# A change to a kernel

A Trainium2 kernel in raw Bass. Each change is traced through the code before it is run; then its result is given, and at the end why.

## The inputs

From the reference program:

~~~python
D_MODEL = 2048
BATCH = 1
SEQ = 256
DEPTH = 1
HEAD_DIM = 128
N_SB_HEADS = 8
N_DSA_HEADS = 8
N_IDX_HEADS = 16
IDX_DIM = 64
ROPE_THETA = 500000.0
ROPE_DIM = HEAD_DIM // 4
IDX_ROPE_DIM = IDX_DIM // 4
MAX_TOPK = 256
D_FF = 5632
CONV_WIDTH = 3
Q_BLOCK = 128
EPS = 1e-6
SB_W = N_SB_HEADS * HEAD_DIM
DSA_W = N_DSA_HEADS * HEAD_DIM
IDX_QW = N_IDX_HEADS * IDX_DIM
IN_SPLITS = (SB_W, SB_W, SB_W, DSA_W, DSA_W, DSA_W, IDX_QW, IDX_DIM, N_IDX_HEADS, D_MODEL, D_MODEL)
IN_COLS = sum(IN_SPLITS)
IN_OFFSETS = tuple(int(v) for v in np.cumsum(IN_SPLITS)[:-1])
kernel_name = "hybrid_stickbreak_dsa_convffn"
_drawn_inputs = setup_inputs
def setup_inputs(seed: int = 0) -> dict:
    key = jax.random.key(seed)
    ks = jax.random.split(key, 13)
    f32 = jnp.float32
    x = jax.random.normal(ks[0], (BATCH, SEQ, D_MODEL), f32)
    positions = jnp.broadcast_to(jnp.arange(SEQ, dtype=jnp.int32), (BATCH, SEQ))
    attn_norm_g = 1.0 + 0.02 * jax.random.normal(ks[1], (D_MODEL,), f32)
    w_in = jax.random.normal(ks[2], (D_MODEL, IN_COLS), f32) * D_MODEL ** -0.5
    q_norm_g = 1.0 + 0.02 * jax.random.normal(ks[3], (HEAD_DIM,), f32)
    k_norm_g = 1.0 + 0.02 * jax.random.normal(ks[4], (HEAD_DIM,), f32)
    w_branch = jax.random.normal(ks[5], (SB_W + DSA_W, D_MODEL), f32) * SB_W ** -0.5
    w_out = jax.random.normal(ks[6], (D_MODEL, D_MODEL), f32) * D_MODEL ** -0.5
    ffn_norm_g = 1.0 + 0.02 * jax.random.normal(ks[7], (D_MODEL,), f32)
    w_up = jax.random.normal(ks[8], (D_MODEL, 2 * D_FF), f32) * D_MODEL ** -0.5
    conv_w = jax.random.normal(ks[9], (CONV_WIDTH, 2 * D_FF), f32) * CONV_WIDTH ** -0.5
    conv_b = 0.01 * jax.random.normal(ks[10], (2 * D_FF,), f32)
    w_down = jax.random.normal(ks[11], (D_FF, D_MODEL), f32) * D_FF ** -0.5
    return {"x": x, "positions": positions, "attn_norm_g": attn_norm_g, "w_in": w_in,
            "q_norm_g": q_norm_g, "k_norm_g": k_norm_g, "w_branch": w_branch, "w_out": w_out,
            "ffn_norm_g": ffn_norm_g, "w_up": w_up, "conv_w": conv_w, "conv_b": conv_b,
            "w_down": w_down}
def setup_inputs(seed=0):
    import zlib
    import numpy as np
    out = dict(_drawn_inputs(seed))
    spreads = {}
    factors = {'attn_norm_g': 3.152, 'q_norm_g': 8.0, 'k_norm_g': 8.0, 'ffn_norm_g': 3.947, 'conv_b': 8.0}
    for name, (base, spread) in spreads.items():
        noise = np.random.default_rng([zlib.crc32(name.encode()), seed]).standard_normal(out[name].shape)
        drawn = base * np.exp(spread * noise) if base else spread * noise
        out[name] = __import__('jax').numpy.asarray(drawn.astype(out[name].dtype))
    for name, factor in factors.items():
        out[name] = (out[name] * factor).astype(out[name].dtype)
    return out
~~~

## The kernel

This version passes the check below. Parts that the changes do not touch are left out, as marked.

~~~python
import math
import numpy as np
import concourse.bass as bass
from concourse import mybir
from contextlib import ExitStack
def hybrid_layer(nc, x, positions, attn_norm_g, w_in, q_norm_g, k_norm_g, w_branch, w_out,
                 ffn_norm_g, w_up, conv_w, conv_b, w_down, out):
    f32 = mybir.dt.float32
    f32r = mybir.dt.float32r
    i32 = mybir.dt.int32
    ACT = mybir.ActivationFunctionType
    ALU = mybir.AluOpType
    AX = mybir.AxisListType
    ds = bass.ds
    P = 128
    S, D = x.shape[1], x.shape[2]
    TH = S // P
    KT = D // P
    HD = 128
    NH = 8
    NI, ID = 16, 64
    FF = w_down.shape[0]
    FT = FF // P
    TOPK = min(256, S // 4)
    EPS = 1e-6
    SCALE = HD ** -0.5
    IDX_SCALE = ID ** -0.5 * NI ** -0.5
    HALF = HD // 4 // 2
    IHALF = ID // 4 // 2
    GRP = 512
    CK = 2
    CPG = KT // CK
    BLOCK = 2 * GRP
    SLOTS = 4
    AHEAD = 3
    NB = 5
    TAIL_AT = 7 * BLOCK
    TAIL = ID + NI
    TAIL_CK = 4
    GATE_AT = TAIL_AT + TAIL
    KEYS = P + S
    C_ROWS = KT // TAIL_CK
    C_HEADS = C_ROWS + NB * 2 * CPG
    C_GATES = C_HEADS + 4 * CPG
    C_BRANCH = C_GATES + 8 * CPG
    C_OUT = C_BRANCH + 4 * CPG
    C_UP = C_OUT + 4 * CPG
    NU = FF // GRP
    C_DOWN = C_UP + NU * 2 * CPG
    for first in (C_ROWS, C_HEADS, C_GATES, C_BRANCH, C_OUT, C_UP, C_DOWN):
        assert first % SLOTS == 0
    NONCAUSAL, TAKEN, MASKED = -1e38, -3e38, -1e30
    ROUND = 1.5 * 2.0 ** 23
    TWO_PI_A, TWO_PI_B = 6.28125, 0.00193500518798828125
    TWO_PI_C = 2 * math.pi - TWO_PI_A - TWO_PI_B
    SIN_MAX = 3.1415925
    FREQS = [float(np.float32(500000.0) ** np.float32(-i / HALF)) for i in range(HALF)]
    ctx = ExitStack()
    with ctx:
        KB = 1024
        ARENA = 206 * KB
        arena = ctx.enter_context(nc.sbuf_tensor("arena", [P, ARENA // 4], f32))
        base = nc.lookup_mloc(arena).addr
        def at(name, shape, offset, dtype=f32):
            assert offset + 4 * int(np.prod(shape)) <= ARENA
            return nc.alloc_sbuf_tensor_at(name, [P, *shape], dtype, offset=base + offset)
        def sem(name):
            return ctx.enter_context(nc.semaphore(name))
# ... lines 69 to 72 left out
        xn = at("xn", [TH, D], 72 * KB)
# ... lines 74 to 112 left out
        rstd2 = at("rstd2", [TH], Z0 + 96)
        top = at("top", [2], Z0 + 128)
        ntop = at("ntop", [2], Z0 + 160)
        psum_e = at("psum_e", [2], Z0 + 192)
        pinv = at("pinv", [2], Z0 + 224)
        sb_scale = at("sb_scale", [1], Z0 + 256)
        ikT = at("ikT", [2, S], 104 * KB)
        iq = at("iq", [TH, 4, ID], 106 * KB)
        iqT = at("iqT", [2, S], 108 * KB)
        relu = [at(f"relu{i}", [2, KEYS], (110 + 3 * i) * KB) for i in range(2)]
        rot_i = at("rot_i", [2, TH, 4, 2 * IHALF], 116 * KB)
        tailT = at("tailT", [S], 125 * KB)
        rows_in = at("rows_in", [6, P], 118 * KB)
        freq = at("freq", [HALF], 121 * KB)
        ang = at("ang", [2, TH, HALF], 121 * KB + 256)
# ... lines 128 to 155 left out
        banks = [ctx.enter_context(nc.psum_tensor(f"bank{i}", [P, 512], f32)) for i in range(8)]
        A, B = banks[:4], banks[4:]
# ... lines 158 to 175 left out
        sin_done = sem("sin_done")
        cos_set = sem("cos_set")
        ss_done = sem("ss_done")
        var_done = sem("var_done")
        inv_done = sem("inv_done")
        rstd_done = sem("rstd_done")
        xn_done = sem("xn_done")
        params_T = sem("params_T")
        params_done = sem("params_done")
        xT_full = sem("xT_full")
        xT_hi = sem("xT_hi")
        xT_lo = sem("xT_lo")
        tailT_half = sem("tailT_half")
# ... lines 189 to 192 left out
        wix_done = sem("wix_done")
        kix_a = sem("kix_a")
        kix_b = sem("kix_b")
        kix_done = sem("kix_done")
        kixT_full = sem("kixT_full")
        ikT_zero = sem("ikT_zero")
        ikT_done = sem("ikT_done")
        score_zero = sem("score_zero")
        iq_rot = sem("iq_rot")
        iq_done = sem("iq_done")
        iqT_full = sem("iqT_full")
        iqT_done = sem("iqT_done")
        sc_full = sem("sc_full")
# ... lines 206 to 285 left out
        def wait_alone(engine, semaphore, value):
            engine.wait_ge(semaphore, value)
            engine.sem_inc(passed, 1)
        def prime(engine, *semaphores):
            for s in semaphores:
                engine.sem_inc(s, 1)
        def wait_full(engine, full, group, count, bank, end):
            if bank < count - 1:
                engine.wait_ge(full, (count - 1) * group + bank + 1)
            else:
                engine.wait_ge(w_used, end)
        @block.sync
        def _(sp):
            def load(slot, dst, src):
                sp.dma_start(dst, src).then_inc(w_landed[slot], 16)
            def load_group(c0, w, step, col, n=CPG, width=GRP, per=CK):
                for j in range(n):
                    wait_alone(sp, lo_done, c0 + j - AHEAD + step)
                    rows = w[j * per * P:(j + 1) * per * P, ds(col, width)]
                    load(j % SLOTS, raw[j % SLOTS][:, :].rearrange("p (k c) -> p k c", k=per),
                         rows.rearrange("(k p) c -> p k c", p=P))
# ... lines 307 to 341 left out
        def _(act):
            def split(c0, step=0, slots=1, width=2 * GRP):
                s = c0 % SLOTS
                act.wait_ge(w_landed[s], 16 * (c0 // SLOTS + 1) + 16 * slots * step)
                if c0 >= SLOTS:
                    act.wait_ge(w_used, c0 - SLOTS + 1 + SLOTS * slots * step)
                act.activation(hi[s][:, 0:width], raw[s][:, 0:width], ACT.Copy)\
                    .then_inc(hi_done, 1)
            def norm_rstd(k):
                act.wait_ge(inv_done, k + 1)
                act.activation(rstd2[:, :], inv2[:, :], ACT.Sqrt).then_inc(rstd_done, 1)
            def transposed_hi(dst, gain, k, kts):
                for kt in kts:
                    act.wait_ge(xT_full, k * KT + kt + 1)
                    act.activation(dst[:, kt, 0:S], B[kt % 4][:, 0:S], ACT.Copy,
                                   scale=params[:, gain + kt:gain + kt + 1]).then_inc(xT_hi, 1)
            prime(act, relu_done)
            for t in range(TH):
# ... lines 360 to 371 left out
                    act.activation(junk[:, t, half * BLOCK:(half + 1) * BLOCK],
                                   y[:, t, half * BLOCK:(half + 1) * BLOCK], ACT.Square,
                                   accum_out=ss[:, t, half:half + 1]).then_inc(ss_done, 1)
            act.wait_ge(params_T, 1)
            act.activation(params[:, :], B[3][:, 0:2 * KT + 8 * FT], ACT.Copy)\
                .then_inc(params_done, 1)
            norm_rstd(0)
            act.wait_ge(rstd_done, 1)
            act.activation(xn[:, 1, 0:GRP], y[:, 1, 0:GRP], ACT.Copy, scale=rstd2[:, 1:2])\
                .then_inc(xn_done, 1)
            split(0, width=TAIL_CK * TAIL)
            act.wait_ge(params_done, 1)
            for c in range(C_ROWS):
                if c + 1 < C_ROWS:
                    split(c + 1, width=TAIL_CK * TAIL)
                transposed_hi(hT, 0, 0, range(TAIL_CK * c, TAIL_CK * (c + 1)))
            for c in range(C_ROWS, C_ROWS + AHEAD):
                split(c)
            act.wait_ge(w_used, C_ROWS)
            act.activation(tailT[0:TAIL, :], A[2][0:TAIL, S:2 * S], ACT.Copy)\
                .then_inc(tailT_half, 1)
            act.wait_ge(angle_done, 1)
            act.activation(trig[:, :, :, :], ang[:, :, :, :], ACT.Sin).then_inc(sin_done, 1)
            def rows_body(b, index):
                for g in range(2):
                    for j in range(CPG):
                        split(C_ROWS + AHEAD + g * CPG + j, b, 2 * CPG // SLOTS)
                        if not index:
                            if (g, j) == (0, 3):
                                act.wait_ge(tail_full, 1)
                                act.activation(tail[:, :, :], B[1][:, 0:TH * TAIL]
                                               .rearrange("p (t c) -> p t c", t=TH),
                                               ACT.Copy).then_inc(tok_done, TH)
                            if (g, j) == (1, 4):
                                act.wait_ge(kixT_full, 1)
                                act.wait_ge(ikT_zero, 1)
                                for h in range(2):
                                    rows = slice(h * ID, (h + 1) * ID)
                                    act.activation(ikT[rows, h, :], B[0][rows, 0:S], ACT.Copy)\
                                        .then_inc(ikT_done, 1)
                            continue
                        if g == 0 and j == 5:
                            act.wait_ge(iqT_full, 1 + b)
                            act.activation(iqT[:, :, :], B[0][:, :], ACT.Copy)\
                                .then_inc(iqT_done, 1)
                        if g == 1 and j in (1, 5):
                            pair = j // 4
                            at0, at1 = (B[1], B[2]) if pair == 0 else (B[3], B[0])
                            act.wait_ge(sc_full, 4 * (b - 1) + 2 * pair + 1)
                            act.activation(relu[pair][:, :, 0:P],
                                           at0[:, 0:2 * P].rearrange("p (h k) -> p h k", h=2),
                                           ACT.Relu).then_inc(relu_done, 1)
                            act.wait_ge(sc_full, 4 * (b - 1) + 2 * pair + 2)
                            act.activation(relu[pair][:, :, P:KEYS],
                                           at1[:, :].rearrange("p (h k) -> p h k", h=2),
                                           ACT.Relu).then_inc(relu_done, 1)
                    for t in range(TH):
                        wait_full(act, tok_full, 2 * b + g, TH, t,
                                  C_ROWS + CPG * (g + 1) + 2 * CPG * b)
                        act.activation(tok[:, ds(NB - 1 - b, 1), t, g * GRP:(g + 1) * GRP],
                                       A[2 * g + t][:, :].unsqueeze(1), ACT.Copy)\
                            .then_inc(tok_done, 1)
# ... lines 434 to 436 left out
            def column_halves(full, done, bank, dst, group, end, tiles=range(4)):
                for ct in tiles:
                    wait_full(act, full, group, 4, ct, end)
                    act.activation(dst[ct][:, :], bank[ct][:, S:2 * S], ACT.Copy).then_inc(done, 1)
            def heads_body(qk, half):
                i = 2 * qk + half
# ... lines 443 to 453 left out
                for r in range(2):
                    act.wait_ge(qn_T, 2 * i + r + 1)
                    act.activation(qkT[:, ds(NH + 2 * i, 2), r * S:(r + 1) * S],
                                   B[r][:, :].rearrange("p (h s) -> p h s", h=2),
                                   ACT.Copy).then_inc(qkT_done, 1)
            act.wait_ge(tok_done, 2 + 4 * NB)
            with act.Fori(0, 2) as qk:
                with act.Fori(0, 2) as half:
                    heads_body(qk, half)
            def gates_body(h):
# ... lines 464 to 489 left out
                for full, done, bank, at_head in ((sb_full, sb_hi, B[2], h),
                                                  (ds_full, ds_hi, B[3], NH + h)):
                    act.wait_ge(full, 1 + h + 1)
                    act.activation(oT[:, ds(at_head, 1), 0:S], bank[:, 0:S].unsqueeze(1),
                                   ACT.Copy).then_inc(done, 1)
            with act.Fori(0, NH) as h:
                gates_body(h)
            def merged_hi(n, ct):
                act.wait_ge(mix_done, 4 * n + ct + 1)
                act.activation(mT[:, ds(4 * n + ct, 1), 0:S], br[0][ct][:, :].unsqueeze(1),
                               ACT.Copy).then_inc(mT_hi, 1)
            def branch_body(n, before):
                for j in range(CPG):
# ... lines 503 to 541 left out
            def gate_half(n, ct):
                wait_full(act, col_full, 16 + n, 4, ct, C_UP + CPG + 2 * CPG * n)
                act.activation(u[0][ct][:, 2:S + 2], A[ct][:, S:2 * S], ACT.Copy)\
                    .then_inc(part_done, 1)
            def val_half(n, ct):
                wait_full(act, bcol_full, 4 + n, 4, ct, C_UP + 2 * CPG + 2 * CPG * n)
                act.activation(u[1][ct][:, 2:S + 2], B[ct][:, S:2 * S], ACT.Copy)\
                    .then_inc(bpart_done, 1)
            def gate_silu(n, ct):
                e = 4 * n + ct
                act.wait_ge(gate_w0, e + 1)
                act.activation(silu[ct][:, :], conv[0][ct % 2][:, :], ACT.Silu,
                               bias=params[:, ds(2 * KT + 3 * 2 * FT + e, 1)])\
                    .then_inc(silu_done, 1)
            def ff_hi(n, ct):
                e = 4 * n + ct
                act.wait_ge(act_done, e + 1)
                act.activation(ffT[:, ds(e, 1), 0:S], conv[1][ct % 2][:, :].unsqueeze(1),
                               ACT.Copy).then_inc(ffT_hi, 1)
            def up_step(n, j):
                if j < 4:
                    val_half(n - 1, j)
                if j in (3, 5, 7, 9):
                    ff_hi(n - 1, (j - 3) // 2)
            def gate_step(n, j):
                if j < 4:
                    gate_half(n, j)
                if j in (3, 5, 7):
                    gate_silu(n, (j - 3) // 2)
                if j == 7:
                    gate_silu(n, 3)
            def up_body(n, before):
                for j in range(2 * CPG):
# ... lines 575 to 581 left out
                    elif j == 7:
                        act.wait_ge(rms_full, 1)
                        act.activation(rms_row[:, :], B[0][:, 0:S], ACT.Copy).then_inc(rms_done, 1)
                    if j >= CPG:
                        gate_step(n, j - CPG)
# ... lines 587 to 589 left out
            LAST = 3 * SLOTS
# ... lines 591 to 600 left out
        def _(dve):
            def split(c0, step=0, slots=1, width=2 * GRP):
                s = c0 % SLOTS
                dve.wait_ge(hi_done, c0 + 1 + SLOTS * slots * step)
                dve.tensor_tensor(lo[s][:, 0:width], raw[s][:, 0:width],
                                  hi[s][:, 0:width].bitcast(f32), ALU.subtract)\
                    .then_inc(lo_done, 1)
            def norm_piece(p, halves):
                cols = slice(p * GRP, (p + 1) * GRP)
                for t in halves:
                    dve.tensor_scalar(xn[:, t, cols], y[:, t, cols], rstd2[:, t:t + 1], None,
                                      ALU.mult).then_inc(xn_done, 1)
            def mean_squares(k, parts):
                dve.wait_ge(ss_done, 2 * TH + 4 * TH * k)
                dve.tensor_reduce(var2[:, :], ss[:, :, 0:parts], AX.X, ALU.add)\
                    .then_inc(var_done, 1)
                dve.wait_ge(var_done, 2 * k + 1)
                dve.tensor_scalar(var2[:, :], var2[:, :], 1.0 / D, EPS, ALU.mult, ALU.add)\
                    .then_inc(var_done, 1)
                dve.wait_ge(var_done, 2 * k + 2)
                dve.reciprocal(inv2[:, :], var2[:, :]).then_inc(inv_done, 1)
            def transposed_lo(dst, gain, k, kts):
                for kt in kts:
                    dve.wait_ge(xT_hi, k * KT + kt + 1)
                    dve.scalar_tensor_tensor(
                        dst[:, kt, S:2 * S], B[kt % 4][:, 0:S],
                        params[:, gain + kt:gain + kt + 1], dst[:, kt, 0:S].bitcast(f32),
                        ALU.mult, ALU.subtract).then_inc(xT_lo, 1)
            prime(dve, score_add, taken_done, sb_done, ds_done)
            steps = [0]
            def then(instruction):
                steps[0] += 1
                instruction.then_inc(trig_step, 1)
                dve.wait_ge(trig_step, steps[0])
# ... lines 635 to 646 left out
            def flat(t):
                return t[:, :, :, :].rearrange("p a b c -> p (a b c)")
            for piece in (TWO_PI_A, TWO_PI_B, TWO_PI_C):
                then(dve.scalar_tensor_tensor(flat(ang), flat(turn), -piece, flat(ang),
                                              ALU.mult, ALU.add))
            then(dve.tensor_scalar(ang[:, 1, :, :], ang[:, 1, :, :], math.pi / 2, None, ALU.add))
            dve.tensor_scalar(flat(ang), flat(ang), SIN_MAX, -SIN_MAX, ALU.min, ALU.max)\
                .then_inc(angle_done, 1)
            dve.wait_ge(const_sel, 2)
            mean_squares(0, 2)
            dve.wait_ge(rstd_done, 1)
            norm_piece(0, [0])
            dve.wait_ge(params_done, 1)
            split(0, width=TAIL_CK * TAIL)
            for c in range(C_ROWS):
                if c + 1 < C_ROWS:
                    norm_piece(c + 1, range(TH))
                    split(c + 1, width=TAIL_CK * TAIL)
                transposed_lo(hT, 0, 0, range(TAIL_CK * c, TAIL_CK * (c + 1)))
            for c in range(C_ROWS, C_ROWS + AHEAD):
                split(c)
            dve.wait_ge(tailT_half, 1)
            dve.tensor_tensor(tailT[0:TAIL, :], A[2][0:TAIL, 0:S], tailT[0:TAIL, :], ALU.add)\
                .then_inc(tailT_done, 1)
            def tables():
                dve.wait_ge(sin_done, 1)
                for r in range(4):
                    for e in range(2):
                        dve.tensor_copy(cos_d[:, r, e * HALF:(e + 1) * HALF], trig[:, 1, r % 2, :])\
                            .then_inc(cos_set, 1)
                        dve.tensor_scalar(sin_d[:, r, e * HALF:(e + 1) * HALF], trig[:, 0, r % 2, :],
                                          (-1.0, 1.0)[e], None, ALU.mult).then_inc(cos_set, 1)
                for e in range(2):
                    dve.tensor_copy(cos_i[:, :, e * IHALF:(e + 1) * IHALF], trig[:, 1, :, 0:HALF:2])\
                        .then_inc(cos_set, 1)
                    dve.tensor_scalar(sin_i[:, :, e * IHALF:(e + 1) * IHALF], trig[:, 0, :, 0:HALF:2],
                                      (-1.0, 1.0)[e], None, ALU.mult).then_inc(cos_set, 1)
            halves = ((0, 0, P), (1, P, KEYS))
            def rows_body(b, index):
                for g in range(2):
                    for j in range(CPG):
                        split(C_ROWS + AHEAD + g * CPG + j, b, 2 * CPG // SLOTS)
                        if not index and (g, j) == (0, 0):
                            tables()
                        if not index and (g, j) == (0, 4):
                            dve.wait_ge(tok_done, TH)
                            dve.tensor_scalar(wix[:, :, :], tail[:, :, ID:TAIL], IDX_SCALE, None,
                                              ALU.mult).then_inc(wix_done, 1)
                        if index and g == 1 and j in (2, 6):
                            pair = j // 4
                            for h in range(2):
                                for t, k0, k1 in halves:
                                    k = 2 * pair + h
                                    dve.wait_ge(relu_done, 1 + 4 * (b - 1) + 2 * pair + t + 1)
                                    dve.wait_ge(score_add, 1 + 8 * (b - 1) + 2 * k + t)
                                    dve.scalar_tensor_tensor(
                                        scores[:, k0:k1], relu[pair][:, h, k0:k1],
                                        wix[:, t, ds(4 * (b - 1) + k, 1)], scores[:, k0:k1],
                                        ALU.mult, ALU.add).then_inc(score_add, 1)
            rows_body(0, False)
            dve.wait_ge(wix_done, 1)
# ... lines 708 to 710 left out
            def column_sums(ready, done, bank, halves_, count, dst, tiles=range(4)):
                for ct in tiles:
                    dve.wait_ge(ready, count + ct + 1)
                    dve.tensor_tensor(dst(ct), bank[ct][:, 0:S].unsqueeze(1),
                                      halves_[ct][:, :].unsqueeze(1), ALU.add).then_inc(done, 1)
            ROUNDS = TOPK // 8 // 4
            def take(i, r):
                for t, k0, k1 in halves:
                    n = 2 * ROUNDS * i + 2 * r + t
                    wait_alone(dve, taken_done, 1 + n)
                    dve.max(best[:, t, :], scores[:, k0:k1]).then_inc(best_done, 1)
                    wait_alone(dve, best_done, n + 1)
                    dve.match_replace(scores[:, k0:k1], best[:, t, :], scores[:, k0:k1], TAKEN)\
                        .then_inc(taken_done, 1)
            def heads_body(qk, half):
                i = 2 * qk + half
                for j in range(CPG):
# ... lines 728 to 737 left out
                    if j == 4:
                        dve.wait_ge(hrstd_done, i + 1)
                        for r in range(4):
                            dve.tensor_tensor(
# ... lines 742 to 744 left out
                                rstd[:, 2 * r:2 * r + 2].unsqueeze(2).to_broadcast([P, 2, HD]),
                                ALU.mult).then_inc(qn_scaled, 1)
                    if j in (3, 5):
                        take(i, j // 4)
# ... lines 749 to 755 left out
            dve.tensor_scalar(bias[:, :], scores[:, :], (NONCAUSAL + TAKEN) / 2, MASKED,
                              ALU.is_gt, ALU.mult).then_inc(bias_raw, 1)
            def gates_body(h):
                for j in range(CPG):
# ... lines 760 to 789 left out
            def merged_lo(n, ct):
                dve.wait_ge(mT_hi, 4 * n + ct + 1)
                dve.tensor_tensor(mT[:, ds(4 * n + ct, 1), S:2 * S],
                                  br[0][ct][:, :].unsqueeze(1),
                                  mT[:, ds(4 * n + ct, 1), 0:S].bitcast(f32), ALU.subtract)\
                    .then_inc(mT_done, 1)
# ... lines 796 to 833 left out
            def u_sum(b, n, ct):
                ready, full_at, done = ((part_done, 64, col_done), (bpart_done, 16, bcol_done))[b]
                dve.wait_ge(ready, full_at + 4 * n + ct + 1)
                dve.tensor_tensor(u[b][ct][:, 2:S + 2], (A, B)[b][ct][:, 0:S],
                                  u[b][ct][:, 2:S + 2], ALU.add).then_inc(done, 1)
            def neighbours(b, n, ct):
                e = 4 * n + ct
                w2, w1, w0 = ((gate_w2, gate_w1, gate_w0), (val_w2, val_w1, val_w0))[b]
                for k, before, done in ((1, w2, w1), (0, w1, w0)):
                    column = 2 * KT + 2 * FT * k + b * FT
                    dve.wait_ge(before, e + 1)
                    dve.scalar_tensor_tensor(conv[b][ct % 2][:, :], u[b][ct][:, k:k + S],
                                             params[:, ds(column + e, 1)], conv[b][ct % 2][:, :],
                                             ALU.mult, ALU.add).then_inc(done, 1)
            def ff_lo(n, ct):
                e = 4 * n + ct
                dve.wait_ge(ffT_hi, e + 1)
                dve.tensor_tensor(ffT[:, ds(e, 1), S:2 * S], conv[1][ct % 2][:, :].unsqueeze(1),
                                  ffT[:, ds(e, 1), 0:S].bitcast(f32), ALU.subtract)\
                    .then_inc(ffT_done, 1)
            def up_step(n, j):
                if j < 4:
                    u_sum(1, n - 1, j)
                if j in (1, 3, 5, 7):
                    neighbours(1, n - 1, j // 2)
                if j in (4, 6, 8, 10):
                    ff_lo(n - 1, (j - 4) // 2)
            def gate_step(n, j):
                if j < 4:
                    u_sum(0, n, j)
                if j % 2:
                    neighbours(0, n, j // 2)
            def up_body(n, before):
                for j in range(2 * CPG):
# ... lines 868 to 872 left out
                    elif j == 2:
                        dve.wait_ge(rstd_done, 2)
                        for t in range(TH):
                            dve.tensor_scalar(diag[:, t, :], ident[:, :], rstd2[:, t:t + 1], None,
                                              ALU.mult).then_inc(diag_done, 1)
                    elif 3 <= j < 7:
                        transposed_lo(h2T, KT, 1, [KT - 4 + j - 3])
# ... lines 880 to 884 left out
            LAST = 3 * SLOTS
# ... lines 886 to 888 left out
            def add_rows(m):
                for t in range(TH):
                    for g in range(2):
                        cols = y[:, t, m * BLOCK + g * GRP:m * BLOCK + (g + 1) * GRP]
                        wait_full(dve, down_full, m, 4, 2 * t + g, C_DOWN + FT * (m + 1))
                        dve.tensor_tensor(cols, A[2 * t + g][:, :], cols, ALU.add)\
                            .then_inc(out_ready, 1)
# ... lines 896 to 909 left out
        def _(pool):
# ... lines 911 to 929 left out
            pool.dma_start(qk_gain[:, 1, :], k_norm_g.partition_broadcast(P))\
                .then_inc(gain_in, 16)
            for i, f in enumerate(FREQS):
                pool.memset(freq[:, i:i + 1], f).then_inc(freq_set, 1)
            pool.memset(one[:, :], 1.0).then_inc(scale_set, 1)
            pool.memset(sb_scale[:, :], SCALE).then_inc(scale_set, 1)
            pool.memset(ikT[:, :, :], 0.0).then_inc(ikT_zero, 1)
            pool.memset(scores[:, :], 0.0).then_inc(score_zero, 1)
            def rotate(dst, src, rot, cos, sin, heads, half, sem_mid, count, sem_end):
                rows = cos.shape[1]
                c = cos[:, :, :].unsqueeze(2).to_broadcast([P, rows, heads, 2 * half])
                s = sin[:, :, :].unsqueeze(2).to_broadcast([P, rows, heads, 2 * half])
                pool.tensor_tensor(rot[:, 0], src(0, 2 * half), c, ALU.mult).then_inc(sem_mid, 1)
                pool.tensor_tensor(rot[:, 1, :, :, 0:half], src(half, 2 * half),
                                   s[:, :, :, 0:half], ALU.mult).then_inc(sem_mid, 1)
                pool.tensor_tensor(rot[:, 1, :, :, half:2 * half], src(0, half),
                                   s[:, :, :, half:2 * half], ALU.mult).then_inc(sem_mid, 1)
                pool.wait_ge(sem_mid, count)
                pool.tensor_tensor(dst, rot[:, 0], rot[:, 1], ALU.add).then_inc(sem_end, 1)
# ... lines 949 to 972 left out
            def gains_body(i):
                pool.wait_ge(qn_scaled, 4 * i + 4)
                for r in range(4):
                    pool.tensor_tensor(
                        qn[:, r, :, :], qn[:, r, :, :],
                        qk_gain[:, r // 2:r // 2 + 1, :].to_broadcast([P, 2, HD]),
                        ALU.mult).then_inc(qn_gain, 1)
                pool.wait_ge(qn_gain, 4 * i + 4)
                rotate(qn[:, :, :, 0:2 * HALF], lambda c0, c1: qn[:, :, :, c0:c1], rot_d, cos_d,
                       sin_d, 2, HALF, qn_rot, 3 * i + 3, qn_done)
            pool.wait_ge(scale_set, 2)
            def stage_sb(h):
                pool.tensor_tensor(sb_k[:, :].unsqueeze(1), qkT[:, ds(h, 1), S:2 * S],
                                   sb_scale[:, :].unsqueeze(1).to_broadcast([P, 1, S]),
                                   ALU.mult).then_inc(staged_qk, 1)
                pool.tensor_copy(sb_q[:, :].unsqueeze(1), qkT[:, ds(h, 1), 0:S])\
                    .then_inc(staged_qk, 1)
            def stage_ds(h):
                pool.tensor_copy(ds_qk[:, :].unsqueeze(1), qkT[:, ds(NH + h, 1), :])\
                    .then_inc(staged_qk, 1)
# ... lines 993 to 1003 left out
            def head_body(h, more):
# ... lines 1005 to 1012 left out
                for t, (k0, k1) in enumerate(((0, P), (P, KEYS))):
                    pool.tensor_scalar(prob[:, k0:k1], prob[:, k0:k1], pinv[:, t:t + 1], None,
                                       ALU.mult).then_inc(prob_done, 1)
                if more:
                    pool.wait_ge(logit_full, h + 1)
# ... lines 1018 to 1051 left out
            def column(first, e):
                return params[:, ds(first + e, 1)].to_broadcast([P, S])
            CONV_B = 2 * KT + 3 * 2 * FT
            def begin(b, n, ct, ready, at_, done):
                e = 4 * n + ct
                if not isinstance(e, int) or e >= 2:
                    pool.wait_ge((silu_done, ffT_done)[b], e - 1)
                pool.wait_ge(ready, at_ + e + 1)
                pool.tensor_tensor(u[b][ct][:, 2:S + 2], u[b][ct][:, 2:S + 2], rms_row[:, :],
                                   ALU.mult).then_inc((gate_scaled, val_scaled)[b], 1)
                pool.wait_ge((gate_scaled, val_scaled)[b], e + 1)
                pool.tensor_tensor(conv[b][ct % 2][:, :], u[b][ct][:, 2:S + 2],
                                   column(2 * KT + 2 * FT * 2 + b * FT, e), ALU.mult)\
                    .then_inc(done, 1)
            def gate_tiles(n):
                for ct in range(4):
                    begin(0, n, ct, col_done, 64, gate_w2)
            def val_tiles(n):
                for ct in range(4):
                    e = 4 * n + ct
                    c = conv[1][ct % 2][:, :]
                    begin(1, n, ct, bcol_done, 16, val_w2)
                    pool.wait_ge(val_w0, e + 1)
                    pool.tensor_tensor(c, c, column(CONV_B + FT, e), ALU.add)\
                        .then_inc(val_bias, 1)
                    pool.wait_ge(val_bias, e + 1)
                    pool.wait_ge(silu_done, e + 1)
                    pool.tensor_tensor(c, c, silu[ct][:, :], ALU.mult).then_inc(act_done, 1)
            pool.wait_ge(rms_done, 1)
            gate_tiles(0)
# ... lines 1082 to 1088 left out
        def _(pe):
            def mm(o, l, r, start, stop):
                return pe.matmul(o, l, r, start=start, stop=stop, skip_group_check=True)
            def rows_chunk(c, slot, src, kts, width, outs, first, last, free, full):
                n = len(kts)
                wh = hi[slot][:, 0:n * width].rearrange("p (k c) -> p k c", k=n)
# ... lines 1095 to 1127 left out
            def transposes(k, kts, src):
                for kt in kts:
                    if kt >= 4:
                        pe.wait_ge(xT_lo, k * KT + kt - 3)
                    for t in range(TH):
                        i = pe.transpose(B[kt % 4][:, t * P:(t + 1) * P],
                                         src[:, t, kt * P:(kt + 1) * P], ident[:, :])
                    i.then_inc(xT_full, 1)
            prime(pe, iqT_full, sb_full, ds_full)
            def keep_warm(count):
                for _ in range(count):
                    pe.transpose(A[0][:, 0:P], ident[:, :], ident[:, :])
# ... lines 1140 to 1143 left out
            for r, (n, at_) in enumerate(((KT, 0), (KT, KT), *((2 * FT, 2 * KT + 2 * FT * k)
                                                               for k in range(4)))):
                i = pe.transpose(B[3][:, at_:at_ + n], rows_in[0:n, r, :], ident[0:n, 0:n])
            i.then_inc(params_T, 1)
            keep_warm(16)
            pe.wait_ge(params_done, 1)
            pe.wait_ge(xn_done, TH)
            transposes(0, range(TAIL_CK), xn)
            for c in range(C_ROWS):
                if c + 1 < C_ROWS:
                    pe.wait_ge(xn_done, TH * (c + 2))
                    transposes(0, range(TAIL_CK * (c + 1), TAIL_CK * (c + 2)), xn)
                pe.wait_ge(xT_lo, TAIL_CK * (c + 1))
                wh = hi[c][:, 0:TAIL_CK * TAIL].rearrange("p (k c) -> p k c", k=TAIL_CK)
                wl = lo[c][:, 0:TAIL_CK * TAIL].rearrange("p (k c) -> p k c", k=TAIL_CK)
                pe.wait_ge(lo_done, c + 1)
                for j in range(TAIL_CK):
# ... lines 1161 to 1164 left out
            def rows_body(b, index):
                for g in range(2):
                    def free(t):
                        if index:
                            pe.wait_ge(tok_done, 2 + 4 * (b - 1) + 2 * g + t + 1)
                    for j in range(CPG):
                        rows_chunk(C_ROWS + g * CPG + j + 1 + 2 * CPG * b, j % SLOTS, hT,
                                   range(CK * j, CK * (j + 1)), GRP,
                                   [(A[2 * g + t], t, 0, GRP) for t in range(TH)], j == 0,
                                   j == CPG - 1, free, tok_full)
                        if not index:
                            if (g, j) == (0, 2):
                                pe.wait_ge(tailT_done, 1)
                                for t in range(TH):
                                    i = pe.transpose(B[1][:, t * TAIL:(t + 1) * TAIL],
                                                     tailT[0:TAIL, t * P:(t + 1) * P],
                                                     ident[0:TAIL, 0:TAIL])
                                i.then_inc(tail_full, 1)
                            if (g, j) == (1, 3):
                                pe.wait_ge(kix_a, 2)
                                pe.wait_ge(kix_done, 1)
                                for t in range(TH):
                                    i = pe.transpose(
                                        B[0][:, t * P:(t + 1) * P],
                                        k_ix[:, t, :, :].rearrange("p e d -> p (e d)"),
                                        ident[:, :])
                                i.then_inc(kixT_full, 1)
                            continue
                        if g == 0 and j == 3:
                            pe.wait_ge(iq_done, 3 * b)
                            pe.wait_ge(relu_done, 1 + 4 * (b - 1))
                            pe.wait_ge(ikT_done, 2)
                            for p2 in range(2):
                                for t in range(TH):
                                    i = pe.transpose(
                                        B[0][:, (2 * p2 + t) * P:(2 * p2 + t + 1) * P],
                                        iq[:, t, 2 * p2:2 * p2 + 2, :]
                                        .rearrange("p h d -> p (h d)"), ident[:, :])
                            i.then_inc(iqT_full, 1)
                        if (g, j) in ((0, 7), (1, 3)):
                            pair = g
                            at0, at1 = (B[1], B[2]) if pair == 0 else (B[3], B[0])
                            pe.wait_ge(iqT_done, b)
                            mm(at0[:, 0:2 * P], iqT[:, pair, 0:P], ikT[:, :, 0:P], True, True)\
                                .then_inc(sc_full, 1)
                            mm(at1[:, :], iqT[:, pair, P:S], ikT[:, :, :], True, True)\
                                .then_inc(sc_full, 1)
            rows_body(0, False)
            with pe.Fori(1, NB) as b:
                rows_body(b, True)
            def heads_body(i):
                def free(ct):
                    pe.wait_ge(col_done, 4 * i - 4 + ct + 1)
                first_group = isinstance(i, int)
                def free0(ct):
                    pe.wait_ge(tok_done, 4 * NB + max(0, ct - 1))
# ... lines 1221 to 1239 left out
            with pe.Fori(0, NH) as h:
                def free_gate(ct):
                    pe.wait_ge(col_done, 16 + 4 * h - 4 + ct + 1)
# ... lines 1243 to 1268 left out
                for bank, v, w, full, ready, done in (
# ... lines 1270 to 1275 left out
                        mm(bank[:, 0:S], v[:, 0, :], w[:, 0:S], True, True)
                        mm(bank[:, P:S], v[:, 1, :], w[:, S:KEYS], False, True).then_inc(full, 1)
            def branch_body(n):
                first_group = isinstance(n, int)
                def free_sb(ct):
                    pe.wait_ge(col_done, 48 + 4 * n - 4 + ct + 1)
                def free_ds(ct):
                    if not first_group:
                        pe.wait_ge(bcol_done, 4 * n - 4 + ct + 1)
# ... lines 1285 to 1298 left out
                    def free_row(t):
                        if m == 0:
                            pe.wait_ge(col_done, 64)
                        else:
                            pe.wait_ge(row_done, 4 * (m - 1) + 2 * g + t + 1)
# ... lines 1304 to 1316 left out
                def free_a(ct):
                    if first_pair:
                        pe.wait_ge(row_done, 6 + max(0, ct - 1))
                    else:
                        pe.wait_ge(col_done, 64 + 4 * n - 4 + ct + 1)
                def free_b(ct):
                    if first_pair:
                        pe.wait_ge(rms_done, 1)
                    else:
                        pe.wait_ge(bcol_done, 16 + 4 * n - 4 + ct + 1)
# ... lines 1327 to 1348 left out
                def free_down(o):
                    if m == 0:
                        pe.wait_ge(col_done, 64 + 4 * NU)
                    else:
                        pe.wait_ge(out_ready, 4 * (m - 1) + o + 1)
# ... lines 1354 to 1360 left out
_INS = ["x", "positions", "attn_norm_g", "w_in", "q_norm_g", "k_norm_g", "w_branch", "w_out",
        "ffn_norm_g", "w_up", "conv_w", "conv_b", "w_down"]
def kernel(**inputs):
# ... lines 1364 to 1367 left out
    for name in _INS:
        a = np.ascontiguousarray(inputs[name])
        arrays[f"in_{name}"] = a
        args.append(nc.dram_tensor(f"in_{name}", a.shape, mybir.dt.from_np(a.dtype),
                                   kind="ExternalInput").ap())
    shape = inputs["x"].shape
    out = nc.dram_tensor("out", shape, mybir.dt.float32, kind="ExternalOutput").ap()
# ... lines 1375 to 1378 left out
~~~

## The check

Each version is built for the chip and then run in the instruction-level simulator with its race detector on. The run must end, and the outputs must be finite and agree with the reference within bounds. A version can fail by a data race, a semaphore race, a deadlock, NaN or inf, wrong values, a read of memory that it has not written, or a refusal by the build. The simulator fills memory that was never written with NaN and refuses most reads of bytes that still belong to an earlier tile.

## Change 1, to the kernel above

~~~diff
--- before.py
+++ after.py
@@ -116,9 +116,11 @@
         psum_e = at("psum_e", [2], Z0 + 192)
         pinv = at("pinv", [2], Z0 + 224)
         sb_scale = at("sb_scale", [1], Z0 + 256)
-        ikT = at("ikT", [2, S], 104 * KB)
+        ikT = at("ikT", [2, S], 104 * KB, f32r)
+        ikT_lo = at("ikT_lo", [2, S], 126 * KB, f32r)
+        iqT_lo = at("iqT_lo", [2, S], 128 * KB, f32r)
         iq = at("iq", [TH, 4, ID], 106 * KB)
-        iqT = at("iqT", [2, S], 108 * KB)
+        iqT = at("iqT", [2, S], 108 * KB, f32r)
         relu = [at(f"relu{i}", [2, KEYS], (110 + 3 * i) * KB) for i in range(2)]
         rot_i = at("rot_i", [2, TH, 4, 2 * IHALF], 116 * KB)
         tailT = at("tailT", [S], 125 * KB)
@@ -179,7 +181,8 @@
         var_done = sem("var_done")
         inv_done = sem("inv_done")
         rstd_done = sem("rstd_done")
-        xn_done = sem("xn_done")
+        xn0_done = sem("xn0_done")
+        xn1_done = sem("xn1_done")
         params_T = sem("params_T")
         params_done = sem("params_done")
         xT_full = sem("xT_full")
@@ -196,6 +199,8 @@
         kix_done = sem("kix_done")
         kixT_full = sem("kixT_full")
         ikT_zero = sem("ikT_zero")
+        ikT_hi = sem("ikT_hi")
+        iqT_hi = sem("iqT_hi")
         ikT_done = sem("ikT_done")
         score_zero = sem("score_zero")
         iq_rot = sem("iq_rot")
@@ -375,14 +380,17 @@
             act.wait_ge(params_T, 1)
             act.activation(params[:, :], B[3][:, 0:2 * KT + 8 * FT], ACT.Copy)\
                 .then_inc(params_done, 1)
+            split(0, width=TAIL_CK * TAIL)
             norm_rstd(0)
+            def norm_piece(p):
+                act.activation(xn[:, 1, p * GRP:(p + 1) * GRP], y[:, 1, p * GRP:(p + 1) * GRP],
+                               ACT.Copy, scale=rstd2[:, 1:2]).then_inc(xn1_done, 1)
             act.wait_ge(rstd_done, 1)
-            act.activation(xn[:, 1, 0:GRP], y[:, 1, 0:GRP], ACT.Copy, scale=rstd2[:, 1:2])\
-                .then_inc(xn_done, 1)
-            split(0, width=TAIL_CK * TAIL)
             act.wait_ge(params_done, 1)
+            norm_piece(0)
             for c in range(C_ROWS):
                 if c + 1 < C_ROWS:
+                    norm_piece(c + 1)
                     split(c + 1, width=TAIL_CK * TAIL)
                 transposed_hi(hT, 0, 0, range(TAIL_CK * c, TAIL_CK * (c + 1)))
             for c in range(C_ROWS, C_ROWS + AHEAD):
@@ -404,16 +412,16 @@
                                                ACT.Copy).then_inc(tok_done, TH)
                             if (g, j) == (1, 4):
                                 act.wait_ge(kixT_full, 1)
-                                act.wait_ge(ikT_zero, 1)
+                                act.wait_ge(ikT_zero, 2)
                                 for h in range(2):
                                     rows = slice(h * ID, (h + 1) * ID)
                                     act.activation(ikT[rows, h, :], B[0][rows, 0:S], ACT.Copy)\
-                                        .then_inc(ikT_done, 1)
+                                        .then_inc(ikT_hi, 1)
                             continue
                         if g == 0 and j == 5:
                             act.wait_ge(iqT_full, 1 + b)
-                            act.activation(iqT[:, :, :], B[0][:, :], ACT.Copy)\
-                                .then_inc(iqT_done, 1)
+                            act.activation(iqT[:, :, :].rearrange("p a s -> p (a s)"),
+                                           B[0][:, :], ACT.Copy).then_inc(iqT_hi, 1)
                         if g == 1 and j in (1, 5):
                             pair = j // 4
                             at0, at1 = (B[1], B[2]) if pair == 0 else (B[3], B[0])
@@ -605,11 +613,9 @@
                 dve.tensor_tensor(lo[s][:, 0:width], raw[s][:, 0:width],
                                   hi[s][:, 0:width].bitcast(f32), ALU.subtract)\
                     .then_inc(lo_done, 1)
-            def norm_piece(p, halves):
-                cols = slice(p * GRP, (p + 1) * GRP)
-                for t in halves:
-                    dve.tensor_scalar(xn[:, t, cols], y[:, t, cols], rstd2[:, t:t + 1], None,
-                                      ALU.mult).then_inc(xn_done, 1)
+            def norm_piece(p):
+                dve.tensor_scalar(xn[:, 0, p * GRP:(p + 1) * GRP], y[:, 0, p * GRP:(p + 1) * GRP],
+                                  rstd2[:, 0:1], None, ALU.mult).then_inc(xn0_done, 1)
             def mean_squares(k, parts):
                 dve.wait_ge(ss_done, 2 * TH + 4 * TH * k)
                 dve.tensor_reduce(var2[:, :], ss[:, :, 0:parts], AX.X, ALU.add)\
@@ -654,13 +660,13 @@
                 .then_inc(angle_done, 1)
             dve.wait_ge(const_sel, 2)
             mean_squares(0, 2)
+            split(0, width=TAIL_CK * TAIL)
             dve.wait_ge(rstd_done, 1)
-            norm_piece(0, [0])
+            norm_piece(0)
             dve.wait_ge(params_done, 1)
-            split(0, width=TAIL_CK * TAIL)
             for c in range(C_ROWS):
                 if c + 1 < C_ROWS:
-                    norm_piece(c + 1, range(TH))
+                    norm_piece(c + 1)
                     split(c + 1, width=TAIL_CK * TAIL)
                 transposed_lo(hT, 0, 0, range(TAIL_CK * c, TAIL_CK * (c + 1)))
             for c in range(C_ROWS, C_ROWS + AHEAD):
@@ -692,6 +698,19 @@
                             dve.wait_ge(tok_done, TH)
                             dve.tensor_scalar(wix[:, :, :], tail[:, :, ID:TAIL], IDX_SCALE, None,
                                               ALU.mult).then_inc(wix_done, 1)
+                        if not index and (g, j) == (1, 4):
+                            dve.wait_ge(ikT_hi, 2)
+                            for h in range(2):
+                                rows = slice(h * ID, (h + 1) * ID)
+                                dve.tensor_tensor(ikT_lo[rows, h, :], B[0][rows, 0:S],
+                                                  ikT[rows, h, :].bitcast(f32), ALU.subtract)\
+                                    .then_inc(ikT_done, 1)
+                        if index and g == 0 and j == 5:
+                            dve.wait_ge(iqT_hi, b)
+                            dve.tensor_tensor(iqT_lo[:, :, :].rearrange("p a s -> p (a s)"),
+                                              B[0][:, :], iqT[:, :, :].bitcast(f32)
+                                              .rearrange("p a s -> p (a s)"),
+                                              ALU.subtract).then_inc(iqT_done, 1)
                         if index and g == 1 and j in (2, 6):
                             pair = j // 4
                             for h in range(2):
@@ -933,7 +952,8 @@
                 pool.memset(freq[:, i:i + 1], f).then_inc(freq_set, 1)
             pool.memset(one[:, :], 1.0).then_inc(scale_set, 1)
             pool.memset(sb_scale[:, :], SCALE).then_inc(scale_set, 1)
-            pool.memset(ikT[:, :, :], 0.0).then_inc(ikT_zero, 1)
+            pool.memset(ikT[:, :, :].bitcast(f32), 0.0).then_inc(ikT_zero, 1)
+            pool.memset(ikT_lo[:, :, :].bitcast(f32), 0.0).then_inc(ikT_zero, 1)
             pool.memset(scores[:, :], 0.0).then_inc(score_zero, 1)
             def rotate(dst, src, rot, cos, sin, heads, half, sem_mid, count, sem_end):
                 rows = cos.shape[1]
@@ -1147,11 +1167,13 @@
             i.then_inc(params_T, 1)
             keep_warm(16)
             pe.wait_ge(params_done, 1)
-            pe.wait_ge(xn_done, TH)
+            pe.wait_ge(xn0_done, 1)
+            pe.wait_ge(xn1_done, 1)
             transposes(0, range(TAIL_CK), xn)
             for c in range(C_ROWS):
                 if c + 1 < C_ROWS:
-                    pe.wait_ge(xn_done, TH * (c + 2))
+                    pe.wait_ge(xn0_done, c + 2)
+                    pe.wait_ge(xn1_done, c + 2)
                     transposes(0, range(TAIL_CK * (c + 1), TAIL_CK * (c + 2)), xn)
                 pe.wait_ge(xT_lo, TAIL_CK * (c + 1))
                 wh = hi[c][:, 0:TAIL_CK * TAIL].rearrange("p (k c) -> p k c", k=TAIL_CK)
@@ -1205,10 +1227,12 @@
                             pair = g
                             at0, at1 = (B[1], B[2]) if pair == 0 else (B[3], B[0])
                             pe.wait_ge(iqT_done, b)
-                            mm(at0[:, 0:2 * P], iqT[:, pair, 0:P], ikT[:, :, 0:P], True, True)\
-                                .then_inc(sc_full, 1)
-                            mm(at1[:, :], iqT[:, pair, P:S], ikT[:, :, :], True, True)\
-                                .then_inc(sc_full, 1)
+                            for out_, q, k in ((at0[:, 0:2 * P], slice(0, P), slice(0, P)),
+                                               (at1[:, :], slice(P, S), slice(0, S))):
+                                mm(out_, iqT[:, pair, q], ikT[:, :, k], True, False)
+                                mm(out_, iqT_lo[:, pair, q], ikT[:, :, k], False, False)
+                                mm(out_, iqT[:, pair, q], ikT_lo[:, :, k], False, True)\
+                                    .then_inc(sc_full, 1)
             rows_body(0, False)
             with pe.Fori(1, NB) as b:
                 rows_body(b, True)
~~~

### Trace

1. The hunks, in order.
   - Buffers: `ikT` (104 KB) and `iqT` (108 KB) become f32r. `ikT_lo` is new at 126 KB and `iqT_lo` at 128 KB.
   - Semaphores: `xn_done` is replaced by `xn0_done` and `xn1_done`; `ikT_hi` and `iqT_hi` are added.
   - ACT prologue: `split(0)` moves before `norm_rstd(0)`, and ACT now writes all pieces of `xn[:, 1]`.
   - ACT rows_body: waits `ikT_zero` 2, increments `ikT_hi` and `iqT_hi`, and flattens the `iqT` view.
   - DVE prologue: `norm_piece` covers only `xn[:, 0]`; `split(0)` comes before the `rstd_done` wait.
   - DVE rows_body: two new subtracts from B[0] write `ikT_lo` and `iqT_lo` and increment `ikT_done` and `iqT_done`.
   - Pool: one more memset, with f32 bitcasts.
   - PE: waits on both xn semaphores; each score matmul becomes three.

2. Space. `[2, S]` in f32r is 2*256*4 = 2048 bytes. `ikT_lo` covers 126 to 128 KB and `iqT_lo` 128 to 130 KB. `tailT` is 1 KB from 125 KB, so it ends exactly at 126 KB. `rows_in` covers 118 to 121 KB, and `ang` ends below 122 KB. The second `relu` ends at 116 KB. All printed neighbours are disjoint. Several allocations are left out, so a tenant of 126 to 130 KB cannot be excluded or asserted. The total arena size does not change.

3. Can the normalisation counts fall short? DVE calls `norm_piece(0)`, then pieces 1, 2, 3 for c = 0, 1, 2. `xn0_done` reaches 4. ACT does the same on `xn1_done`. PE waits 1 and 1 first, then `c + 2`: 2 at c=0, 3 at c=1, 4 at c=2. At c=3 there is no wait. Each count has one producer, so 1+1 cannot be met by two increments of one engine. The columns of piece p are 512p to 512p+511, which are the four kt of chunk p. Both halves therefore exist before the transposes.

4. Does ACT read its own `rstd2` too early? `act.wait_ge(rstd_done, 1)` stands between `norm_rstd(0)` and `norm_piece(0)`, and `rstd_done` is incremented by the Sqrt itself. `y[:, 1]` was already read by the same engine's Square passes. The halves written by DVE and ACT are disjoint. Nothing remains open there.

5. Does the early split make a cycle? ACT runs `wait params_T`, the params copy, then `split(0)` needing `w_landed[0]` 16, then `norm_rstd(0)` needing `inv_done` 1. DVE runs `mean_squares(0, 2)`, which gives `inv_done`, before its own `split(0)`, which needs `hi_done` 1. ACT's hi conversion needs nothing from DVE's lo. `mean_squares` needs only `ss_done`, issued before the params copy. The order is acyclic. For c0 = 0 there is no `w_used` condition, so hi[0] and lo[0] are at their first use; their printed position shows no alias with the prologue buffers.

6. ikT chain, b = 0. PE at (1,3) transposes `k_ix` into B[0] and increments `kixT_full`. ACT at (1,4) waits 1 there and `ikT_zero` 2, which Pool's two memsets reach together, so both buffers are zero. ACT writes `ikT[0:64, 0]` and `ikT[64:128, 1]`, giving `ikT_hi` 2. DVE waits for that 2, subtracts over the same rows, and gives `ikT_done` 2. The unwritten diagonal halves of `ikT` and `ikT_lo` are memset zeros. DVE's wait on ACT carries ACT's wait on the memsets, so the new writes to `ikT_lo` are ordered after Pool's.

7. Could ACT and DVE meet in B[0]? The PSUM page of the Trainium skill says any two engines in one bank and quadrant at one time collide, reads included. DVE starts only after both ACT reads completed (`ikT_hi` 2). PE's next write to B[0] is at b=1, (0,3), behind `pe.wait_ge(ikT_done, 2)`, which DVE now supplies after its reads. No overlap exists.

8. iqT chain. At b=1, PE's transposes raise `iqT_full` to 2 (primed at 1), and ACT waits `1 + b` = 2. ACT writes `iqT`, so `iqT_hi` = 1. DVE waits 1 and writes `iqT_lo`, so `iqT_done` = 1. PE waits 1 at (0,7). At b=2 the values are 3, 2, 2; at b=4 they are 5, 4, 4. Each wait equals the running total. The two new semaphores each have one producer.

9. Reuse of `iqT` and `iqT_lo` at b=2. ACT waits `iqT_full` 3, incremented by a transpose that follows all b=1 score matmuls on PE. The TensorE page of the Trainium skill states that matmuls complete in program order, so the reads are over. DVE's b=1 read of `iqT` preceded `iqT_done` 1, which PE awaited. `iqT_lo` is written behind `iqT_hi` 2, thus behind the same point. For pair 1, `at1` is B[0]: DVE's read of the transposes ended before `iqT_done` b. The next transposes wait `relu_done` 1+4(b-1), which covers the last Relu read of B[0].

10. Can DVE's new waits stall the pipeline? At (0,5) it first splits relative chunk 8, whose slot needs five chunks used, j = 0 to 4, by which time PE has passed (0,3). PE at j=5 and 6 needs chunks 5 and 6, already split. ACT's copy comes after its own split of chunk 8 and needs only `iqT_full`. PE's wait at (0,7) is then met. At (1,4) of b=0, chunk 15 is split before the wait, while `kixT_full` comes after PE's use of chunk 11. The `kix` producers are left out; `tables`, a printed DVE input to that path, precedes (1,4).

11. Arithmetic. Each output runs hi·hi with start True, lo·hi, then hi·lo with stop True. The two outputs lie in different banks, so no start clears another open group. `sc_full` still grows 2 per pair, 4 per trip, fitting `4 * (b - 1) + 2 * pair + 1`. Only the lo·lo term is lost, as in the projections' split. Widths are 256 and 512 columns, each within a bank.

12. Operand legality. DVE takes one PSUM tensor and one SBUF tensor, both starting at partition 0 or 64. Pool touches SBUF only. B[0] `[P, 512]` matches the flattened `[2, 256]`; `ikT[rows, h, :]` is `[64, 256]`. ACT and DVE produce f32r, as for `hi` and `lo`. The memset writes zeros through an f32 view; zero is unchanged by rounding. The Trainium skill does not say whether a builder objects to an f32 producer of f32r bytes.

13. Weighing. No printed line gives a failure. The riskiest new access is DVE's read of B[0] into `iqT_lo` and PE's later overwrite; `pe.wait_ge(iqT_done, b)` closes it. The remaining doubt is an unseen tenant of 126 to 130 KB, and the f32 memset. The forecast is that the version passes.

Verdict before the run: it passes the check (chance of passing: 77 in 100).

### Result

The version passed the check.

## Why change 1 passed

A near version failed with a semaphore race:

~~~text
SemaphoreRace: PE (I-4750) waits for semaphore $130 xn_done >= 2, which can be met by DVE (I-2642) (incremented it to 1), DVE (I-2644) (incremented it to 2) and also by Activation (I-1272) (incremented it to 3), Activation (I-1273) (incremented it to 4): on hardware the wait may pass after either.
~~~

From that version to this one:

~~~diff
--- before.py
+++ after.py
@@ -182,5 +182,6 @@
         inv_done = sem("inv_done")
         rstd_done = sem("rstd_done")
-        xn_done = sem("xn_done")
+        xn0_done = sem("xn0_done")
+        xn1_done = sem("xn1_done")
         params_T = sem("params_T")
         params_done = sem("params_done")
@@ -384,5 +385,5 @@
             def norm_piece(p):
                 act.activation(xn[:, 1, p * GRP:(p + 1) * GRP], y[:, 1, p * GRP:(p + 1) * GRP],
-                               ACT.Copy, scale=rstd2[:, 1:2]).then_inc(xn_done, 1)
+                               ACT.Copy, scale=rstd2[:, 1:2]).then_inc(xn1_done, 1)
             act.wait_ge(rstd_done, 1)
             act.wait_ge(params_done, 1)
@@ -615,5 +616,5 @@
             def norm_piece(p):
                 dve.tensor_scalar(xn[:, 0, p * GRP:(p + 1) * GRP], y[:, 0, p * GRP:(p + 1) * GRP],
-                                  rstd2[:, 0:1], None, ALU.mult).then_inc(xn_done, 1)
+                                  rstd2[:, 0:1], None, ALU.mult).then_inc(xn0_done, 1)
             def mean_squares(k, parts):
                 dve.wait_ge(ss_done, 2 * TH + 4 * TH * k)
@@ -1167,9 +1168,11 @@
             keep_warm(16)
             pe.wait_ge(params_done, 1)
-            pe.wait_ge(xn_done, TH)
+            pe.wait_ge(xn0_done, 1)
+            pe.wait_ge(xn1_done, 1)
             transposes(0, range(TAIL_CK), xn)
             for c in range(C_ROWS):
                 if c + 1 < C_ROWS:
-                    pe.wait_ge(xn_done, TH * (c + 2))
+                    pe.wait_ge(xn0_done, c + 2)
+                    pe.wait_ge(xn1_done, c + 2)
                     transposes(0, range(TAIL_CK * (c + 1), TAIL_CK * (c + 2)), xn)
                 pe.wait_ge(xT_lo, TAIL_CK * (c + 1))
~~~

The weakest place is PE's start of the first transposes. The change gives DVE `xn[:, 0]` and ACT `xn[:, 1]` for every piece, so PE needs both engines' writes. `pe.wait_ge(xn0_done, 1)` and `pe.wait_ge(xn1_done, 1)`, then `c + 2` on each, count one producer apiece, so neither engine can stand in for the other.

In the near version both engines incremented `xn_done`, and PE waited for `TH` = 2. The message names that wait: DVE's increments to 1 and 2 can meet it, and so can Activation's. DVE's pieces 0 and 1 alone reach 2, with no wait on ACT's piece 0 between them, so PE could read columns 0 to 511 of `xn[:, 1]` too early.

In the kernel before the change the shared name was safe. ACT wrote its one piece before its `split(0)`, and DVE's `split(0)` waited for that `hi_done` before the next `norm_piece`. Afterwards only DVE incremented. The change moves both `split(0)` calls ahead of the normalisation and leaves ACT incrementing throughout, which removes that order.

The deciding rule, that a wait must not be reachable by different unordered increments, comes from the message. The counts come from the code. The chip's behaviour is not run.

The trace in hindsight. The forecast was right. Step 3 decided it: one producer per count, and waits 1, 2, 3, 4 on each semaphore. It did not mention the order through `hi_done` that moving `split(0)` removes.

Step 6 is false in "The unwritten diagonal halves": ACT and DVE write the diagonal blocks, `[0:64, 0]` and `[64:128, 1]`. The memset zeros that remain are off the diagonal. Step 5 is also false in "their printed position": the lines that place `hi` and `lo` are left out, so no printed line shows where they lie.

Left-out lines carried step 2 (tenants of 126 to 130 KB), step 5 (placement of `hi` and `lo`) and step 10 (the `kix` producers). The pass settles for the simulator that no fault was caught there and that the build accepts the f32 memset of f32r buffers.

To carry over. When work counted on one semaphore is divided between two engines, or a split that ordered them is moved, check whether one engine's increments alone can reach the consumer's wait. Equal totals do not show that both halves were written.
